# A change to a kernel

A Trainium2 kernel in Tile. Each change is traced through the code before it is run; then its result is given, and at the end why.

## The inputs

From the reference program:

~~~python
D_MODEL = 1024
BATCH = 1
SEQ = 1024
DEPTH = 1
RET_HEADS = 4
RET_DK = 256
RET_DV = 512
RET_CHUNK = 128
RET_QK_W = RET_HEADS * RET_DK
RET_V_W = RET_HEADS * RET_DV
ATT_GROUPS = ((128, 1), (512, 4), (2048, 16))
N_ATT_GROUPS = len(ATT_GROUPS)
ATT_HEADS_PER_GROUP = 4
ATT_HEAD_DIM = 128
ATT_GROUP_W = ATT_HEADS_PER_GROUP * ATT_HEAD_DIM
N_ATT_HEADS = N_ATT_GROUPS * ATT_HEADS_PER_GROUP
REL_BUCKETS = 32
REL_MAX_DIST = 2048
D_FF = 4 * D_MODEL
N_BRANCHES = 2
RMS_EPS = 1e-6
GN_EPS = 1e-5
ROPE_BASE = 10000.0
IN_SIZES = ([RET_QK_W, RET_QK_W, RET_V_W, RET_V_W]
            + [ATT_GROUP_W] * (3 * N_ATT_GROUPS)
            + [D_MODEL] * N_BRANCHES)
IN_COLS = sum(IN_SIZES)
IN_OFFSETS = [sum(IN_SIZES[:i + 1]) for i in range(len(IN_SIZES) - 1)]
kernel_name = "hybrid_retention_dilated_attn_block"
_drawn_inputs = setup_inputs
def setup_inputs(seed: int = 0) -> dict:
    key = jax.random.key(seed)
    ks = jax.random.split(key, 18)
    nrm = jax.random.normal
    f32 = jnp.float32
    return {
        "x": nrm(ks[0], (BATCH, SEQ, D_MODEL), f32),
        "c": nrm(ks[1], (BATCH, D_MODEL), f32),
        "w_ada": nrm(ks[2], (DEPTH, D_MODEL, 6 * D_MODEL), f32) * D_MODEL ** -0.5,
        "b_ada": nrm(ks[3], (DEPTH, 6 * D_MODEL), f32) * 0.02,
        "norm1_g": 1.0 + 0.02 * nrm(ks[4], (DEPTH, D_MODEL), f32),
        "w_in": nrm(ks[5], (DEPTH, D_MODEL, IN_COLS), f32) * D_MODEL ** -0.5,
        "rel_bias": nrm(ks[6], (REL_BUCKETS, N_ATT_HEADS), f32) * 0.5,
        "ret_gn_g": 1.0 + 0.02 * nrm(ks[7], (DEPTH, RET_V_W), f32),
        "ret_gn_b": 0.02 * nrm(ks[8], (DEPTH, RET_V_W), f32),
        "w_ret_out": nrm(ks[9], (DEPTH, RET_V_W, D_MODEL), f32) * RET_V_W ** -0.5,
        "w_att_out": nrm(ks[10], (DEPTH, ATT_GROUP_W, D_MODEL), f32) * ATT_GROUP_W ** -0.5,
        "w_o": nrm(ks[11], (DEPTH, D_MODEL, D_MODEL), f32) * D_MODEL ** -0.5,
        "norm2_g": 1.0 + 0.02 * nrm(ks[12], (DEPTH, D_MODEL), f32),
        "w_ff1": nrm(ks[13], (DEPTH, D_MODEL, D_FF), f32) * D_MODEL ** -0.5,
        "w_ff2": nrm(ks[14], (DEPTH, D_FF, D_MODEL), f32) * D_FF ** -0.5,
        "norm_f_g": 1.0 + 0.02 * nrm(ks[15], (D_MODEL,), f32),
    }
def setup_inputs(seed=0):
    import zlib
    import numpy as np
    out = dict(_drawn_inputs(seed))
    spreads = {}
    factors = {'norm1_g': 5.291,
     'ret_gn_g': 21.418,
     'ret_gn_b': 21.525,
     'norm2_g': 13.749,
     'norm_f_g': 21.063,
     'rel_bias': 14.762}
    for name, (base, spread) in spreads.items():
        noise = np.random.default_rng([zlib.crc32(name.encode()), seed]).standard_normal(out[name].shape)
        drawn = base * np.exp(spread * noise) if base else spread * noise
        out[name] = __import__('jax').numpy.asarray(drawn.astype(out[name].dtype))
    for name, factor in factors.items():
        out[name] = (out[name] * factor).astype(out[name].dtype)
    return out
~~~

## The kernel

This version passes the check below. Parts that the changes do not touch are left out, as marked.

~~~python
import itertools
import math
from contextlib import ExitStack
import numpy as np
import concourse.bass as bass
import concourse.tile as tile
from concourse import mybir
from concourse._compat import with_exitstack
F32 = mybir.dt.float32
F32R = mybir.dt.float32r
AF = mybir.ActivationFunctionType
ALU = mybir.AluOpType
AX = mybir.AxisListType
P = 128
D = 1024
S = 1024
NK = D // P
H = 4
C = 128
NC = S // C
DV = 512
# ... lines 22 to 28 left out
GATES = tuple(i for i in range(16) if not any(i in c for c in COVER))
# ... lines 30 to 34 left out
CS_ONE = 140
CS_MH = 141
CS_W = 149
# ... lines 38 to 43 left out
VC_W = 104
class Steps:
# ... lines 46 to 50 left out
        self.marks.append(sum(len(loads) for loads, _, _ in self.steps))
    def add(self, body, loads=(), manual=False):
        self.steps.append((list(loads), body, manual))
    def run(self, pre):
# ... lines 55 to 62 left out
                raw = self.pool.tile([P, 1024], F32, tag="raw", name=f"raw{i}")
# ... lines 64 to 99 left out
        for s, (loads, body, manual) in enumerate(self.steps):
            prepare(s, len(loads))
            mine = weights_of(s)
            args = [r for r in results[s] if r is not None]
# ... lines 104 to 111 left out
def block_kernel(ctx, tc, io, stop=None, dbg=None):
    nc = tc.nc
    ctx.enter_context(tc.manual_schedule())
    def fv(t):
        return t.bitcast(F32)
    dram = ctx.enter_context(tc.tile_pool(name="dram", bufs=1, space=bass.MemoryType.DRAM))
    cst = ctx.enter_context(tc.tile_pool(name="cst", bufs=1))
    wraw = ctx.enter_context(tc.tile_pool(name="wraw", bufs=3))
    whl = ctx.enter_context(tc.tile_pool(name="whl", bufs=3))
# ... lines 121 to 132 left out
    def ps_s(name, shape=(P, 512)):
        return PS["p"].tile(list(shape), F32, tag="s", bufs=PS["n"], name=name)
    vec = cst.tile([P, VC_W], F32, name="vec")
    ct = cst.tile([P, CS_W], F32, name="ct")
    mods = cst.tile([P, 48], F32, name="mods")
# ... lines 138 to 145 left out
    ones = ct[:, CS_ONE:CS_ONE + 1]
    mhalf = ct[:, CS_MH:CS_MH + 8]
    SH1, SC1, G1, SH2, SC2, G2 = (8 * i for i in range(6))
    steps = Steps(nc, wraw, 3)
    def split_w(raw):
        hi = whl.tile([P, 1024], F32R, tag="wh", name=raw.name + "h")
        lo = whl.tile([P, 1024], F32R, tag="wl", name=raw.name + "l")
# ... lines 153 to 156 left out
    def mm3(outs, w, xs, first, last, skip=False):
        wh, wl = w
        for o, (xh, xl) in zip(outs, xs):
            nc.tensor.matmul(o, wl, xh, start=first, stop=False, skip_group_check=skip)
        for o, (xh, xl) in zip(outs, xs):
            nc.tensor.matmul(o, wh, xl, start=False, stop=False, skip_group_check=skip)
        for o, (xh, xl) in zip(outs, xs):
            nc.tensor.matmul(o, wh, xh, start=False, stop=last, skip_group_check=skip)
    def wk(w, k):
        return w[0][:, k * P:(k + 1) * P], w[1][:, k * P:(k + 1) * P]
    ORDER = ("11", "s1", "s3", "s2", "12", "22", "s4")
    OPERAND = {"11": "11", "12": "21", "s1": "t1", "s2": "t2", "s3": "t3", "22": "t4", "s4": "22"}
    BANK = {"11": 0, "12": 0, "s1": 1, "s4": 1, "s2": 2, "s3": 3, "22": 3}
    class Blocks:
# ... lines 171 to 175 left out
        def prep(self, *items):
            for q, n in items:
                b11, b12 = self.raw[q, 1][:, :512], self.raw[q, 1][:, 512:]
                b21, b22 = self.raw[q, 2][:, :512], self.raw[q, 2][:, 512:]
                if self.low and self.low[:2] == (q, {"s2": "s1", "s4": "s2"}.get(n)):
                    self.flush()
                if n[0] == "s":
                    if n == "s1":
                        self.s[q] = self.sums(f"{self.name}s{q}")
                    src = self.s[q][:, int(n == "s3")]
                    x, y = {"s1": (b21, b22), "s2": (src, b11), "s3": (b21, b11), "s4": (src, b12)}[n]
                    nc.vector.tensor_add(src, x, y)
                else:
                    src = {"11": b11, "12": b12, "22": b22}[n]
                kind = self.slots.pop(0)
                t = self.place(kind, f"{self.name}w{q}{n}")
                nc.scalar.copy(t[:, :512], src)
                self.flush()
                self.low = q, n, t, src
                self.w[q, n] = t, kind
        def flush(self):
            if self.low:
                _, _, t, src = self.low
                self.low = None
                nc.vector.tensor_sub(t[:, 512:], src, fv(t[:, :512]))
        def mm(self, q, n, ms=range(4)):
            if self.low and self.low[:2] == (q, n):
                self.flush()
            bank = BANK[n]
# ... lines 205 to 213 left out
        def post(self, q, n):
# ... lines 215 to 232 left out
        def run(self, items, sums, before=lambda q, n: None, after=lambda q, n: None, ahead=lambda q, n: False,
                rate=lambda q: 9, between=lambda q, n: None):
# ... lines 235 to 250 left out
    r0 = ExitStack()
    right0 = r0.enter_context(tc.tile_pool(name="right0", bufs=1, side="right"))
# ... lines 253 to 260 left out
    decay = right0.tile([P, H * C], F32, name="decay")
    cs = right0.tile([P, 2, S], F32, name="cossin")
    x_ctx = ExitStack()
    xpool = x_ctx.enter_context(tc.tile_pool(name="xpool", bufs=1, reuse_waits="tile"))
    def x4(name, dt=F32):
        return xpool.tile([P, 1024], dt, tag="x", bufs=26, name=name)
    xt, rb1 = [], []
# ... lines 268 to 272 left out
    def ada_load(i):
        early[i] = x4(f"em{i}")
        nc.sync.dma_start(early[i], io["w_ada"][i])
    def rstd_rows(acc, name, pool, meanwhile=None, more=()):
# ... lines 277 to 279 left out
        for i, t in enumerate(accs):
            for b in range(nb):
                nc.tensor.matmul(ss[:, b:b + 1], t[:, b * P:(b + 1) * P], ones, start=i == 0 and (b == 0 or not more),
                                 stop=i + 1 == len(accs), skip_group_check=bool(more))
        if meanwhile:
            meanwhile()
        return rstd_of(ss[:, :nb], name, pool)
    def rstd_of(ss, name, pool):
        nb = ss.shape[1]
        rs = pool.tile([P, 8], F32, tag="rs", bufs=2, name=name + "rs")
        nc.vector.tensor_scalar(rs[:, :nb], ss, 1.0 / D, RMS_EPS, op0=ALU.mult, op1=ALU.add)
        nc.gpsimd.tensor_tensor(rs[:, :nb], rs[:, :nb], mhalf[:, :nb], op=ALU.pow)
        return rs
    def rstd_bcast(rs, b0, nb, name):
        rb = ps_s(name + "rb")
        for b in range(nb):
            nc.tensor.matmul(rb[:, b * P:(b + 1) * P], rs[:, b0 + b:b0 + b + 1].to_broadcast([P, P]),
                             ident, start=True, stop=True)
        return rb[:, :nb * P]
    bs1 = xpool.tile([P, NK], F32, name="bs1")
# ... lines 300 to 308 stand in the diff
        limits = iter(limits)
        first["release"] = lambda: issue(next(limits))
    def late_low(f=None):
        if first["lows"]:
            first["lows"].pop()()
        if f:
            first["lows"].append(f)
    def plain_split(k, ts):
        nc.scalar.mul(hh[k][:, ts], xt[k][:, ts], a1[:, k:k + 1])
    def plain_low(k):
        nc.vector.scalar_tensor_tensor(hl[k], xt[k], a1[:, k:k + 1], fv(hh[k]), op0=ALU.mult, op1=ALU.subtract)
    def scale_mod(k):
        mod1(k, (SC1,))
        nc.vector.scalar_tensor_tensor(a1[:, k:k + 1], mods[:, SC1 + k:SC1 + k + 1], bs1[:, k:k + 1],
                                       vec[:, VC_N1 + k:VC_N1 + k + 1], op0=ALU.add, op1=ALU.mult)
    def shift_mod(k):
        mod1(k, (SH1,))
        sh = mods[:, SH1 + k:SH1 + k + 1]
        nc.vector.tensor_add(sh, sh, vec[:, VC_BADA + SH1 + k:VC_BADA + SH1 + k + 1])
    def h_scale(k, j):
        t = xt[k][:, 512 * j:512 * j + 512]
        nc.vector.scalar_tensor_tensor(t, t, a1[:, k:k + 1], rb1[0][:, 512 * j:512 * j + 512],
                                       op0=ALU.mult, op1=ALU.mult)
    def h_split(k, j):
        ts, sh = slice(512 * j, 512 * j + 512), mods[:, SH1 + k:SH1 + k + 1]
        t, hi, lo = xt[k][:, ts], hh[k][:, ts], hl[k][:, ts]
        nc.scalar.activation(hi, t, AF.Identity, bias=sh)
        late_low(lambda: nc.vector.scalar_tensor_tensor(lo, t, sh, fv(hi), op0=ALU.add, op1=ALU.subtract))
    def bias_rows(g):
        ps = ps_s(f"pb{g}")[:12, :384]
# ... lines 339 to 341 left out
    def bias_out(g):
        nc.sync.dma_start(brow_d[g], bias_cut(rows, g)[:12])
        for a in range(4):
            src = brow_d[g][4 * g + a:4 * g + a + 1]
            nc.sync.dma_start(bias_d[g][a], src.to_broadcast([P, 384]))
# ... lines 347 to 351 left out
    def mod_prep(i):
        def prep(raw):
            nc.vector.scalar_tensor_tensor(raw, raw, 1.0, cb, op0=ALU.mult, op1=ALU.mult,
                                           accum_out=mods[:, i:i + 1])
            nc.vector.tensor_add(mods[:, i:i + 1], mods[:, i:i + 1], vec[:, VC_BADA + i:VC_BADA + i + 1])
# ... lines 357 to 359 left out
    def proj_mm(ps, w, ks=range(NK)):
# ... lines 361 to 384 left out
    R = {}
    def open_ret():
        x_ctx.close()
        R["p"] = ret_ctx.enter_context(tc.tile_pool(name="ret", bufs=1, reuse_waits="tile"))
    def etile(name, dt=F32):
        return R["p"].tile([P, 1024], dt, tag="E", bufs=12, name=name)
    y_d = [dram.tile([P, 4, 2, 512], F32, name=f"y{h}") for h in range(H)]
    yt_d = {n: [dram.tile([P, 2, 512], F32, name=f"y{n}{h}") for h in range(H)] for n in ("t1", "t2", "t3", "t4")}
    YB = ("11", "12", "21", "22")
    WN = ("11", "12", "22", "s1", "s2", "s3", "s4")
    wv_d = {n: [dram.tile([P, 1024], F32, name=f"wrv{n}{j}") for j in range(4)] for n in WN}
# ... lines 396 to 402 stand in the diff
            nc.sync.dma_start(d[n][j], io[src][WB[n], j])
            if n == "s3":
                quarter_sums(d, io[src], j)
    def quarter_sums(d, src, j):
        s1, s2, s3, s4 = (d[f"s{i}"][j] for i in (1, 2, 3, 4))
        def add(out, x):
            nc.gpsimd.dma_start(out, x, accum_op=ALU.add, max_dma_last_dim=8192)
        add(s1, src[3, j])
        add(s3, src[0, j])
        nc.gpsimd.dma_start(s2, s1)
        add(s2, src[0, j])
        nc.gpsimd.dma_start(s4, s2)
        add(s4, src[1, j])
    def gn_signs():
        for i, v in enumerate((VC_GNG, VC_GNB)):
            nc.vector.tensor_copy(gnv[i][:, :16], vec[:, v:v + 16])
            nc.vector.tensor_scalar_mul(gnv[i][:, 16:], vec[:, v:v + 16], -1.0)
    def sums_of(h):
        b11, b12, b21, b22 = (y_d[h][:, i] for i in range(4))
        t1, t2, t3, t4 = (yt_d[n][h] for n in ("t1", "t2", "t3", "t4"))
# ... lines 423 to 438 left out
    v_d = [dram.tile([P, NC, 2, DV], F32, name=f"vd{h}") for h in range(H)]
# ... lines 440 to 444 left out
            t = whl.tile([P, 1024], F32, tag="wl", name="qk01").rearrange("p (a b c) -> p a b c", a=2, b=4)
# ... lines 446 to 453 left out
            v = whl.tile([P, 1024], F32R, tag="wh", name="v00").rearrange("p (a b) -> p a b", a=2)
# ... lines 455 to 459 left out
        src = hd["qk", i]
# ... lines 461 to 465 left out
            t = whl.tile([P, 1024], F32R, tag=("wh", "wl")[i], name=f"j{i}")
# ... lines 467 to 483 left out
        ps = ps_s(f"sT{h}{c}")
# ... lines 485 to 535 left out
    def chunk(h, c, ahead, w=None):
# ... lines 537 to 549 left out
        st, sh, sl = R["state"], R["sh"], R["sl"]
# ... lines 551 to 600 left out
        nc.vector.tensor_scalar(on, po, ba[:, 0:1], gr, op0=ALU.subtract, op1=ALU.mult)
# ... lines 602 to 607 left out
    def wsplit(ap):
        return ap, split_w
    va_d = [dram.tile([S, 512], F32, name=f"vad{g}") for g in range(3)]
    aq_d = {(p, g, a): dram.tile([P, S], F32, name=f"aqd{p}{g}{a}") for p in range(2) for g in range(3) for a in range(2)}
    h12_d = [dram.tile([P, 2, 512], F32, name=f"h12d{m}") for m in range(4)]
    xn, wa = [], []
    def x_load(k):
        xt.append(x4(f"xt{k}"))
# ... lines 616 to 622 stand in the diff
        if len(wa) == kk:
            wa.append([x4(f"wv{kk}"), None, None])
        for cs_ in parts:
            nc.sync.dma_start(wa[kk][0][:, cs_], io["w_av"][kk][:, cs_])
    def wa_split(kk, parts=(slice(0, 1024),)):
        if wa[kk][1] is None:
            wa[kk][1:] = [whl.tile([P, 1024], F32R, tag=t, name=f"wv{kk}{t}") for t in ("wh", "wl")]
# ... lines 630 to 666 stand in the diff
        wh, wl = (fv(t) for t in wa[0][1:])
        plain_low(0)
        nc.vector.tensor_sub(wa[0][2][:, H0], wa[0][0][:, H0], wh[:, H0])
        av = [ps_s(f"av{c}") for c in range(NC)]
        def mms(k, parts, cs_=range(NC)):
            w, ws = wa[k // 2][1:], slice((k % 2) * 512, (k % 2) * 512 + 512)
            for c in cs_:
# ... lines 674 to 691 stand in the diff
                    plain_split(k + 1, ts)
                if k % 2 == 1:
                    wa_split((k + 1) // 2)
# ... lines 695 to 703 stand in the diff
                mms(k, [(hh, 1)])
# ... lines 705 to 777 stand in the diff
            return
        if n == "s1":
            nc.scalar.mul(r2, ps, -1.0)
            return
        if n == "22":
            nc.scalar.mul(r1, ps, -1.0)
        elif n == "s3":
            nc.vector.tensor_sub(r2, r2, ps)
        else:
            nc.vector.tensor_add(r1, r1, ps)
        blk = {"12": "11", "s4": "12", "s3": "22", "22": "21"}[n]
# ... lines 789 to 802 stand in the diff
        for i in range(4):
            dst = va_d[0][2 * C * i:2 * C * (i + 1)].rearrange("(a p) x -> p a x", p=P)
            nc.gpsimd.dma_start(dst, t.rearrange("p (a x) -> p a x", a=2), accum_op=ALU.add)
# ... lines 806 to 898 stand in the diff
        XA["11", m] = hh[2 * m][:, :512], hl[2 * m][:, :512]
        XA["21", m] = hh[2 * m + 1][:, :512], hl[2 * m + 1][:, :512]
        XA["22", m] = hh[2 * m + 1][:, 512:], hl[2 * m + 1][:, 512:]
        XA["t4", m] = hh[2 * m][:, 512:], hl[2 * m][:, 512:]
    def sums_of_h(name, ms=range(4)):
        for m in ms:
            k = 2 * m + 1
            e, o = xt[2 * m], xt[k]
            e0, e1, o0, o1 = e[:, :512], e[:, 512:], o[:, :512], o[:, 512:]
            sh = mods[:, SH1 + k:SH1 + k + 1]
            if name == "t1":
                r = e0
                nc.vector.tensor_sub(r, e0, e1)
            elif name == "t3":
                r = e1
                nc.vector.scalar_tensor_tensor(r, e1, dsh1[:, m:m + 1], o1, op0=ALU.add, op1=ALU.subtract)
            elif name == "t2":
                r = e0
                nc.vector.scalar_tensor_tensor(r, o1, sh, e0, op0=ALU.add, op1=ALU.add)
            else:
                r = o0
                if name == "t4s":
                    nc.vector.scalar_tensor_tensor(r, o0, sh, e0, op0=ALU.add, op1=ALU.subtract)
                    continue
            if name != "t4":
                t = x4(f"xa{name}{m}", F32R)
                XA[name, m] = t[:, :512], t[:, 512:]
            hi, lo = XA[name, m]
            nc.scalar.copy(hi, r)
            late_low(lambda lo=lo, r=r, hi=hi: nc.vector.tensor_sub(lo, r, fv(hi)))
# ... lines 929 to 934 left out
    def a_load(q, part):
        pair = PAIRS[q]
        src = io[{"g": "w_gate2", "a": "w_aq"}.get(pair[0]) or f"w_r{pair[1]}"]
        i = 2 * pair[1] + pair[2] if pair[0] == "a" else pair[-1]
        if q == 0 or q % 2 == 0 and part == 2:
            r = x4(f"wa{q}{part}")
        else:
            r = wraw.tile([P, 1024], F32, tag="raw", name=f"wa{q}{part}")
        nc.sync.dma_start(r, src[2 * i + part - 1])
        BA.raw[q, part] = r
    def a_place(kind, name):
        return x4(name, F32R) if kind == "x" else whl.tile([P, 1024], F32R, tag=kind, name=name)
# ... lines 947 to 954 left out
    def a_out(q, n, x, y=None):
# ... lines 956 to 973 left out
        if n in ("12", "21"):
            if pair[0] == "g":
                dst = gate_d[GATES[2 * pair[1] + i]]
            elif pair[0] == "a":
                dst = aq_d[pair[2], pair[1], i]
# ... lines 979 to 994 left out
    gate_d = [dram.tile([P, S], F32, name=f"gated{i}") for i in range(16)]
    BA = Blocks("qa", XA, ["x"] * 4 + ["wh", "wl"] * 3, lambda kind: True, a_place, a_two, a_temps, a_out)
    def queries_keys(ahead):
        a_load(1, 1)
        a_load(1, 2)
        for _ in range(4):
            copy_block()
        sums = [(q, n) for q in range(NA) for n in ORDER][4:]
        def before(q, n):
            if n == ORDER[0] and q + 2 < NA:
                for part in (1, 2):
                    a_load(q + 2, part)
        turns = []
# ... lines 1008 to 1013 stand in the diff
                next(turns[0], None) or None
            if n == ORDER[-1] and PAIRS[q][0] == "r":
                while turns:
                    drain(turns.pop())
                turns.append(rotate(q))
            if q == NA - 1 and n in ("s1", "s4"):
                v_load(n == "s4")
            if q == NA - 1 and n in ("12", "22"):
                v_w(0, int(n == "22"))
                v_low(0, int(n == "22"))
        BA.run([(q, n) for q in range(NA) for n in ORDER], sums, before, after, lambda q, n: n == "s2", lambda q: 1 if q == 0 else 2)
        while turns:
            drain(turns.pop())
# ... lines 1027 to 1037 stand in the diff
            lo = V["w", i, j] = v_place(i, "l", j)
            nc.sync.dma_start(fv(lo), wv_d[n][2 * hp + j])
    def v_w(i, j):
        lo, hi, sign = V["w", i, j], v_place(i, "h", j), float(VPLAN[VSEQ[i][1]][1])
        nc.scalar.activation(hi, fv(lo), AF.Copy, scale=sign)
        V["w", i, j] = hi, lo
        V["low", i, j] = lo, hi, sign
    def v_low(i, j):
        lo, hi, sign = V.pop(("low", i, j))
        if sign > 0:
            nc.vector.tensor_sub(lo, fv(lo), fv(hi))
        else:
            nc.vector.scalar_tensor_tensor(lo, fv(lo), -1.0, fv(hi), op0=ALU.mult, op1=ALU.subtract)
# ... lines 1051 to 1057 stand in the diff
            xh, xl = (t[:, p * P:p * P + P] for t in XA[x, m])
            wh, wl = (t[:, 512 * (m % 2):512 * (m % 2) + 512] for t in V["w", i, m // 2])
            mm3([V["ps", bank, p]], (xh, xl), [(wh, wl)], new and m == 0, m == 3, True)
# ... lines 1061 to 1070 stand in the diff
            nc.scalar.mul(r2, ps, -1.0)
            return
        t = V["r", p].rearrange("p (a b) -> p a b", a=2)
        if n != "s4" and i > len(VSEQ) - 4:
            t = x4(f"vo{i}{p}", F32R).rearrange("p (a b) -> p a b", a=2)
        elif n != "s4":
            t = wraw.tile([P, 2, DV], F32R, tag="raw", name=f"vo{i}{p}")
        if n == "22":
# ... lines 1079 to 1090 stand in the diff
            if i + 2 <= last:
                v_load(i + 2)
            for p in range(4):
                v_mm(i, p)
# ... lines 1095 to 1100 stand in the diff
                        v_low(i + 1, 0)
                if p == 2 and i < last:
                    v_low(i + 1, 1)
                if i == last - 2 and p == 2:
                    fetch(0)
                if i == last - 2 and p == 3:
                    first["release"]()
                if i == last - 1 and p in (1, 2):
                    jit_qk(p - 1)
                if i == last - 1 and p == 3:
                    ahead(2)
                if i == last and p == 0:
# ... lines 1113 to 1115 left out
        v_post(*V["post"].pop())
# ... lines 1117 to 1121 left out
        R["sh"] = R["p"].tile([P, 2, DV], F32R, name="stateh")
        R["sl"] = R["p"].tile([P, 2, DV], F32R, name="statel")
        banks(False)
    steps.add(first_values, manual=True)
    steps.add(more_values, manual=True)
    steps.add(queries_keys, manual=True)
# ... lines 1128 to 1135 left out
    A = {}
    att_ctx = ExitStack()
    right_ctx = ExitStack()
    def open_att():
        ret_ctx.close()
        r0.close()
        A["r1"] = right_ctx.enter_context(tc.tile_pool(name="right1", bufs=1, side="right", reuse_waits="tile"))
        A["p"] = att_ctx.enter_context(tc.tile_pool(name="att", bufs=1, reuse_waits="tile"))
# ... lines 1144 to 1177 left out
    def bias_load(pair):
        bt = A["p"].tile([P, 1280], F32, tag="bias", name=f"bias{pair}")
        A["bias"] = bt
        for g in range(3):
            for a in range(2):
                src = bias_d[g][2 * pair + a]
                if g < 2:
                    dst = bt[:, 512 * g + 256 * a:512 * g + 256 * a + 256]
                    off, w = 127, 256
                else:
                    dst = bt[:, 1024 + 128 * a:1024 + 128 * a + 128]
# ... lines 1189 to 1197 left out
    def q_prep(pair, g, a):
        def prep(raw):
            hi, lo = ring(f"qh{pair}{g}{a}"), ring(f"ql{pair}{g}{a}")
            nc.scalar.mul(hi, raw, QSCALE)
            nc.vector.scalar_tensor_tensor(lo, raw, QSCALE, fv(hi), op0=ALU.mult, op1=ALU.subtract)
            A["q", g, a] = (hi, lo)
        return prep
    def k_split(pair, g, a, ps):
        hi, lo = ring(f"kh{pair}{g}{a}"), ring(f"kl{pair}{g}{a}")
        src, h_, l_ = by_blocks(ps, g), shaped(hi, g), shaped(lo, g)
# ... lines 1208 to 1215 left out
        for bank in SB[g]:
# ... lines 1217 to 1256 left out
        for blk in range(8):
# ... lines 1258 to 1267 left out
        return bass.AP(tensor=t.tensor, offset=t.offset + 512 * o + 256 * pair, ap=ap)
    def v_tile(pair, g, j, n):
        if g == 0:
            return A["r1"].tile([P, S], F32R, tag="att", bufs=8, name=f"{n}{pair}{g}{j}")
# ... lines 1272 to 1276 left out
    def v_split(pair, g, low=True):
# ... lines 1278 to 1285 left out
        hi, lo = A["v", g, j]
# ... lines 1287 to 1299 left out
        return bass.AP(tensor=t.tensor, offset=t.offset, ap=ap)
# ... lines 1301 to 1339 left out
        for blk in range(8):
# ... lines 1341 to 1394 left out
            ah = A["r1"].tile([P, S], F32R, tag="att", bufs=8, name=f"ah{h}")
            al = A["r1"].tile([P, S], F32R, tag="att", bufs=8, name=f"al{h}")
# ... lines 1397 to 1420 left out
    def weave_pv(main, n, pair, *groups):
        parts, waits = sum(4 * len(PT[g]) for g in groups), 2 * len(groups) + 1
# ... lines 1423 to 1494 left out
                t = A["r1"].tile([P, S], F32, tag="att", bufs=8, name=f"g0{i}s")
# ... lines 1496 to 1525 left out
        ps = ps_mm("gate9")
# ... lines 1527 to 1541 left out
    def open_mh():
        hpool_ctx.close()
        G["mh"] = mh_ctx.enter_context(tc.tile_pool(name="mh", bufs=1, reuse_waits="tile"))
# ... lines 1545 to 1547 left out
        sh = mods[:, SH2:SH2 + NK].rearrange("p (m j) -> p m j", j=2)
# ... lines 1549 to 1551 left out
    def k4_mm(ps, w, f, xs, ks=range(4)):
# ... lines 1553 to 1578 left out
    RPLAN = {"11": ("11", -1, "a"), "s1": ("t1", 1, "c"), "s2": ("t2", 1, "a"), "s4": ("22", 1, "c"),
             "s3": ("t3", -1, "a"), "12": ("21", 1, "b"), "22": ("t4", -1, "a")}
    RSEQ = [(n, c) for n in RPLAN for c in range(2)]
    Q = {"ps": {}, "post": [], "last": [], "todo": []}
# ... lines 1583 to 1623 left out
        return A["r1"].tile([P, 1024], F32R, tag="att", bufs=8, name=name)
    def r_w(i, s):
        lo, hi = Q["w", i, s], r_place(i, "h", s)
# ... lines 1627 to 1631 left out
        bank = RPLAN[n][2]
        new = n in ("11", "s1", "12") and c == 0
        if new and bank != "c":
            Q["ps", bank, p] = ps_s(f"ro{bank}{p}")
        hi, lo = Q["w", i, p // 2]
# ... lines 1637 to 1640 left out
        ps = Q["ps", RPLAN[n][2], p]
# ... lines 1642 to 1648 left out
        dst = {"11": e[:, :512], "12": e[:, :512], "s2": e[:, 512:], "s4": e[:, 512:]}.get(n)
# ... lines 1650 to 1667 left out
            nc.vector.scalar_tensor_tensor(ga, Q["ps", "a", p], -1.0, ga, op0=ALU.mult, op1=ALU.mult)
# ... lines 1669 to 1677 left out
            t = A["r1"].tile([P, S], F32R, tag="att", bufs=8, name=f"m{i}{hf}")
# ... lines 1679 to 1727 left out
    steps.add(ret_out, manual=True)
    def x1_load(f, src=None):
# ... lines 1730 to 1805 left out
            t = wraw.tile([P, 1024], F32, tag="raw", name=f"w1r{q}{part}")
# ... lines 1807 to 1809 left out
        BF.raw[q, part] = t
    def f_place(kind, name):
        if kind[:3] == "att":
            return A["r1"].tile([P, 1024], F32R, tag="att", bufs=8, name=name)
        if kind == "g1":
            return G["p"].tile([P, 1024], F32R, tag="g1", bufs=8, name=name)
        return whl.tile([P, 1024], F32R, tag=kind, name=name)
# ... lines 1817 to 1842 left out
        r = A["r1"].tile([P, 2, 512], F32, tag="att", bufs=8, name=f"as{q}{part}")
# ... lines 1844 to 1854 left out
    def x_split(name, m, src, pool, tag, bufs, k=None):
# ... lines 1856 to 1864 left out
        sh = mods[:, SH2 + k:SH2 + k + 1]
        nc.scalar.activation(hi, src, AF.Identity, bias=sh)
# ... lines 1867 to 1885 left out
        BF.ps[0][0] = t
        BF.mm(1, "12")
        low = None
# ... lines 1889 to 1933 left out
        low = t4(0)
        BF.post(0, "s2")
        low()
        low = t4(1)
        BF.post(1, "s2")
        low()
        low = t4(2)
# ... lines 1941 to 1952 left out
        BF.ps[2][0] = t
# ... lines 1954 to 1987 left out
    PLAN = {"11": (0, "a", "11", 1), "s1": (3, "c", "22", -1), "s2": (4, "a", "12", 1), "s4": (2, "c", "12", 1),
# ... lines 1989 to 1996 left out
                A["r1"].tile([P, S], F32R, tag="att", bufs=8, name=name + "l"))
# ... lines 1998 to 2018 left out
            lo = A["r1"].tile([P, S], F32R, tag="att", bufs=8, name=f"b{i}{j}l")
# ... lines 2020 to 2022 left out
        lo = B["x", i, j]
        hi = G["p"].tile([P, S], F32R, tag="g1", bufs=8, name=f"b{i}{j}h")
# ... lines 2025 to 2040 left out
            nc.vector.tensor_add(src, *{"s1": (b21, b22), "s2": (src, b11), "s4": (src, b12)}[n])
        else:
            src = {"11": b11, "12": b12, "22": b22}[n]
        hi, lo = mh(f"w2h{i}{p}"), mh(f"w2l{i}{p}")
# ... lines 2045 to 2048 left out
        bank = PLAN[n][1]
        if n in ("11", "s1", "12"):
            B["ps", bank, p] = ps_s(f"f2{bank}{i}{p}")
        ps, (wh, wl) = B["ps", bank, p], B["w", i, p]
# ... lines 2053 to 2056 left out
        _, bank, (r, t), sign = PLAN[SEQ[i][1]]
# ... lines 2058 to 2060 left out
        nc.vector.scalar_tensor_tensor(x, B["ps", bank, p], g, x, op0=ALU.mult, op1=ALU.add)
# ... lines 2062 to 2106 left out
        def prep(raw):
            hi, lo = b_tiles(f"a{t}")
            nc.scalar.copy(hi, raw)
            nc.vector.tensor_sub(lo, raw, fv(hi))
            M["a", t] = (hi, lo)
# ... lines 2112 to 2126 left out
        def prep(raw):
            for f in range(2):
                src = raw[:, 512 * f:512 * f + 512]
                hi, lo = mh(f"wlh{j}{f}"), mh(f"wll{j}{f}")
                nc.scalar.copy(hi, src)
                nc.vector.tensor_sub(lo, src, fv(hi))
                WL[2 * j + f] = (hi, lo)
# ... lines 2134 to 2198 left out
    steps.add(ff1, manual=True)
    steps.add(ff2_blocks, manual=True)
# ... lines 2201 to 2237 left out
    kk = 1024 // width
# ... lines 2239 to 2247 left out
    cossin = np.stack([np.cos(ang), np.sin(ang)], axis=1).astype(f)
    cst = np.zeros((P, CS_W), f)
    decay = np.zeros((P, H * C), f)
# ... lines 2251 to 2275 left out
def pack(x, c, w_ada, b_ada, norm1_g, w_in, rel_bias, ret_gn_g, ret_gn_b,
         w_ret_out, w_att_out, w_o, norm2_g, w_ff1, w_ff2, norm_f_g):
    A = np.asarray
# ... lines 2279 to 2314 left out
    arrays, io = {}, {}
    for name, a in packed.items():
        arrays[f"in_{name}_dram"] = a
        io[name] = nc.dram_tensor(f"in_{name}_dram", a.shape, mybir.dt.from_np(a.dtype), kind="ExternalInput").ap()
# ... lines 2319 to 2324 left out
~~~

## The check

Each version is built for the chip and then run in the instruction-level simulator with its race detector on. The run must end, and the outputs must be finite and agree with the reference within bounds. A version can fail by a data race, a semaphore race, a deadlock, NaN or inf, wrong values, a read of memory that it has not written, or a refusal by the build. The simulator fills memory that was never written with NaN and refuses most reads of bytes that still belong to an earlier tile. Tile gives a tile its slot at its first write; tiles of one tag take their slots in the order in which the code first writes them, while other ready work may be reordered; a deadlock over slots is found when the kernel is built.

## Change 1, to the kernel above

~~~diff
--- before.py
+++ after.py
@@ -300,9 +300,7 @@
     rel = xpool.tile([P, 12], F32, name="rel")
     dsh1 = xpool.tile([P, NK // 2], F32, name="dsh1")
     ss1 = xpool.tile([P, NK], F32, name="ss1")
-    rsn = xpool.tile([P, NC], F32, name="rsn")
     first = {"lows": []}
-    rs_d = dram.tile([1, S], F32, name="rsd")
     def bias_cut(t, g):
         return t[0][:, 384 * g:384 * g + 384] if g < 2 else t[1][:, :384]
     def startup(issue, prepare, limits):
@@ -396,7 +394,8 @@
     ws_d = {n: [dram.tile([P, 1024], F32, name=f"wro{n}{j}") for j in range(4)] for n in WN}
     WB = {"s1": 2, "s3": 2, "11": 0, "12": 1, "22": 3}
     copies = [(d, src, n, j) for d, src in ((wv_d, "w_rv"), (ws_d, "w_ret_out"))
-              for ns in (("s1", "s3"), ("11",), ("12",), ("22",)) for j in range(4) for n in ns]
+              for ns in (("s1", "s3"), ("11",), ("12",), ("22",)) for j in range(4) for n in ns
+              if src != "w_rv" or n not in ("11", "12")]
     def copy_block():
         if copies:
             d, src, n, j = copies.pop(0)
@@ -616,7 +615,7 @@
         nc.sync.dma_start(xt[k], io["xT"][k])
     def xn_load(b):
         xn.append(x4(f"xn{b}"))
-        nc.sync.dma_start(xn[b], io["x"].rearrange("c p d -> (c p) d").rearrange("(p b) d -> b p d", b=NC)[b])
+        nc.sync.dma_start(xn[b], io["x"][b])
     def xn_square(b):
         nc.scalar.activation(xn[b], xn[b], AF.Square, accum_out=ss1[:, b:b + 1])
     def wa_load(kk, parts=(slice(0, 1024),)):
@@ -630,37 +629,35 @@
         raw, hi, lo = wa[kk]
         for cs_ in parts:
             nc.scalar.copy(hi[:, cs_], raw[:, cs_])
-            if kk > 0:
-                nc.gpsimd.tensor_sub(lo[:, cs_], raw[:, cs_], fv(hi[:, cs_]))
     def first_values(ahead):
         H0, H1 = slice(0, 512), slice(512, 1024)
+        nc.sync.dma_start(vec, io["vec"])
         nc.sync.dma_start(cb, io["c"].to_broadcast([P, D]))
         nc.scalar.dma_start(rel[:32], io["rel_bias"])
         for g in range(3):
             nc.scalar.dma_start(bias_cut(onehot, g)[:33], io["onehot"][:, 384 * g:384 * g + 384])
-        nc.scalar.dma_start(vec, io["vec"])
-        nc.gpsimd.dma_start(ct, io["cst"])
+        nc.scalar.dma_start(ct, io["cst"])
         nc.vector.memset(rel[32:33], 1.0)
         loads = []
         for k in range(NK):
+            loads += [(xn_load, b) for b in {3: (0, 1, 2), 4: (3, 4), 5: (5,), 6: (6, 7)}.get(k, ())]
             loads += [(ada_load, SC1 + k), (x_load, k)]
             if k == 0:
                 loads.append((wa_load, 0, (H0, H1)))
             if k in (2, 4, 6):
                 loads.append((wa_load, k // 2))
-            loads += [(xn_load, b) for b in {3: (0, 1, 2, 3), 4: (4, 5), 5: (6, 7)}.get(k, ())]
         loads += [(ada_load, SH1 + k) for k in (0, 2, 4, 6)] + [(u_load, 0)]
-        loads += [(ada_load, SH1 + k) for k in (1, 3, 5, 7)]
+        loads += [(ada_load, SH1 + k) for k in (1, 3, 5, 7)] + [(u_load, 1)]
         def more(n):
             for f, *args in [loads.pop(0) for _ in loads[:n]]:
                 f(*args)
         more(17)
         nc.scalar.activation(cb, cb, AF.Silu)
-        wa_split(0, (H0,))
         nc.vector.tensor_scalar_add(bs1, vec[:, VC_BADA + SC1:VC_BADA + SC1 + NK], 1.0)
         for g in range(3):
             bias_rows(g)
         scale_mod(0)
+        wa_split(0, (H0,))
         plain_split(0, H0)
         plain_split(0, H1)
         wa_split(0, (H1,))
@@ -674,18 +671,11 @@
                 for x, j in parts:
                     nc.tensor.matmul(av[c], x[k][:, c * C:(c + 1) * C], w[j][:, ws], start=k == 0 and (x, j) == (hh, 0),
                                      stop=k == NK - 1 and (x, j) == (hl, 0), skip_group_check=True)
+        squares = {2: (0, 1, 2), 3: (3, 4), 4: (5,), 5: (6, 7)}
         for k in range(NK):
-            more((2, 3, 4, 5, 6, 9, 0, 0)[k])
-            for b in {2: (0, 1), 3: (2, 3), 4: (4, 5), 5: (6, 7)}.get(k, ()):
+            more((2, 3, 4, 5, 6, 9, 2, 0)[k])
+            for b in squares.get(k, ()):
                 xn_square(b)
-            if k == 5:
-                rs = rstd_of(ss1, "n1", xpool)
-                rb1.append(x4("rb1"))
-                nc.gpsimd.dma_start(rs_d.rearrange("o (p b) -> (o p) b", b=NC), rs)
-                nc.gpsimd.dma_start(rb1[0], rs_d.to_broadcast([P, S]))
-                for j in (0, 4):
-                    src = bass.AP(tensor=rs_d.tensor, offset=rs_d.offset + P * j, ap=[[1, P], [P, 4]])
-                    nc.gpsimd.dma_start(rsn[:, j:j + 4], src)
             if k + 1 < NK:
                 scale_mod(k + 1)
                 for ts in (H0, H1):
@@ -695,9 +685,12 @@
                 plain_low(k + 1)
                 if k == 0:
                     nc.vector.tensor_sub(wa[0][2][:, H1], wa[0][0][:, H1], wh[:, H1])
-            if k == 6:
-                for m in range(4):
-                    shift_mod(2 * m)
+                if k % 2 == 1:
+                    raw, hi, lo = wa[(k + 1) // 2]
+                    nc.vector.tensor_sub(lo, raw, fv(hi))
+            if k == 5:
+                rs = rstd_of(ss1, "n1", xpool)
+                rb1.append(x4("rb1"))
             if k == 0:
                 mms(k, [(hh, 0)])
                 mms(k, [(hl, 0)])
@@ -705,73 +698,96 @@
             elif k < NK - 1:
                 mms(k, [(hh, 1), (hh, 0)])
                 mms(k, [(hl, 0)])
-            if k == 6:
-                for m in range(4):
-                    h_scale(2 * m, 0)
-                    h_split(2 * m, 0)
-                u_w(0, 0, "pool")
-                u_w(0, 1, "pool")
-                late_low()
+        for m in range(4):
+            shift_mod(2 * m)
+        u_w(0, 0)
+        u_w(0, 1)
+        late_low()
         for c in range(NC):
             mms(NK - 1, [(hh, 1), (hh, 0), (hl, 0)], [c])
             if c % 2 == 0:
                 t = x4(f"avo{c}")
             o = t[:, DV * (c % 2):DV * (c % 2) + DV]
-            nc.scalar.mul(o, av[c], rsn[:, c:c + 1])
+            nc.scalar.mul(o, av[c], rs[:, c:c + 1])
             nc.sync.dma_start(va_d[0][c * C:(c + 1) * C], o)
+            if c in (3, 5):
+                j = (c - 3) // 2
+                nc.scalar.copy(rb1[0][:, 512 * j:512 * j + 512], rstd_bcast(rs, 4 * j, 4, f"n1{j}"))
+            if c == 3:
+                h_scale(0, 0)
+                h_split(0, 0)
+        for m in range(1, 4):
+            h_scale(2 * m, 0)
+            h_split(2 * m, 0)
+        late_low()
     UPLAN = {"11": ("11", 1, "a"), "12": ("21", 1, "b"), "s1": ("t1", 1, "c"), "s2": ("t2", -1, "a"),
              "s4": ("22", 1, "c"), "s3": ("t3", -1, "a"), "22": ("t4", -1, "a")}
-    USEQ = list(UPLAN)
+    USEQ = [("r0", "11"), ("r1", "11"), ("r0", "12"), ("r1", "12")] + [("av", n) for n in UPLAN]
     U = {}
+    m11_d = [dram.tile([P, 4, 512], F32, name=f"m11d{hp}") for hp in range(2)]
     def u_place(i, part, j):
         name = f"uw{part}{i}{j}"
         return whl.tile([P, 1024], F32R, tag="w" + part, name=name) if i % 2 == 0 else x4(name, F32R)
-    def u_raw(dst, blk, j):
-        nc.sync.dma_start(dst, io["w_av2"][("11", "12", "21", "22").index(blk), j])
+    def u_block(i, blk, j):
+        s, b = USEQ[i][0], ("11", "12", "21", "22").index(blk)
+        return io["w_av2"][b, j] if s == "av" else io["w_rv"][b, 2 * int(s[1]) + j]
     def u_load(i):
-        n = USEQ[i]
+        n = USEQ[i][1]
         for j in range(2):
-            if n in ("s1", "s3"):
-                U["sum", n == "s3", j] = t = x4(f"usum{i}{j}")
-                u_raw(t, "21", j)
-        for j in range(2):
-            if i == 0:
-                U["more", i, j] = x4(f"uraw{j}")
+            if i in (1, 7):
+                t = x4(f"ur{i}{j}")
+            elif i in (3, 5, 9):
+                t = whl.tile([P, 1024], F32, tag=("wh", "wl")[j], name=f"ur{i}{j}")
             else:
-                U["more", i, j] = whl.tile([P, 1024], F32, tag=("wh", "wl")[j], name=f"um{i}{j}")
-            u_raw(U["more", i, j], {"s1": "22", "s2": "11", "s4": "12", "s3": "11"}.get(n, n), j)
-    def u_sum(i):
-        for j in range(2):
-            s = U["sum", USEQ[i] == "s3", j]
-            nc.gpsimd.tensor_add(s, s, U["more", i, j])
-    def u_w(i, j, low="dve"):
-        n = USEQ[i]
-        sign = float(UPLAN[n][1])
-        src = U["sum", n == "s3", j] if n[0] == "s" else U["more", i, j]
+                t = wraw.tile([P, 1024], F32, tag="raw", name=f"ur{i}{j}")
+            U["raw", i, j] = t
+            nc.sync.dma_start(t, u_block(i, "21" if n[0] == "s" else n, j))
+    def u_add(i):
+        n = USEQ[i][1]
+        for blk in {"s1": ("22",), "s2": ("22", "11"), "s4": ("11", "12"), "s3": ("11",)}[n]:
+            for j in range(2):
+                if n == "s4":
+                    U["raw", i, j] = U["raw", i - 2, j]
+                nc.gpsimd.dma_start(U["raw", i, j], u_block(i, blk, j), accum_op=ALU.add, max_dma_last_dim=8192)
+    def u_w(i, j):
+        sign, src = float(UPLAN[USEQ[i][1]][1]), U["raw", i, j]
         hi, lo = u_place(i, "h", j), u_place(i, "l", j)
         nc.scalar.activation(hi, src, AF.Copy, scale=sign)
         U["w", i, j] = hi, lo
-        if low == "pool":
-            nc.gpsimd.tensor_sub(lo, src, fv(hi))
-        elif sign > 0:
+        if sign > 0:
             late_low(lambda: nc.vector.tensor_sub(lo, src, fv(hi)))
         else:
             late_low(lambda: nc.vector.scalar_tensor_tensor(lo, src, -1.0, fv(hi), op0=ALU.mult, op1=ALU.subtract))
     def u_mm(i, p, ms=range(4)):
-        n = USEQ[i]
+        s, n = USEQ[i]
         x, _, bank = UPLAN[n]
-        new = n in ("11", "12", "s1")
+        new = n in ("11", "s1") or (s, n) == ("av", "12")
+        bank = s, "a" if s != "av" and n == "12" else bank, p
         if new and ms[0] == 0:
-            U["ps", bank, p] = ps_s(f"u{bank}{p}")
+            U["ps", bank] = ps_s("u" + "".join(map(str, bank)))
         for m in ms:
             xh, xl = (t[:, p * P:p * P + P] for t in XA[x, m])
             wh, wl = (t[:, 512 * (m % 2):512 * (m % 2) + 512] for t in U["w", i, m // 2])
-            mm3([U["ps", bank, p]], (xh, xl), [(wh, wl)], new and m == 0, m == 3, True)
+            mm3([U["ps", bank]], (xh, xl), [(wh, wl)], new and m == 0, m == 3, True)
     def u_post(i, p):
-        n = USEQ[i]
-        ps = U["ps", UPLAN[n][2], p]
+        s, n = USEQ[i]
+        if s != "av":
+            ps, hp = U["ps", (s, "a", p)], int(s[1])
+            if n == "11":
+                if p % 2 == 0:
+                    U["m", s] = x4(f"um{s}{p}")
+                t = U["m", s][:, 512 * (p % 2):512 * (p % 2) + 512]
+                nc.scalar.copy(t, ps)
+                nc.sync.dma_start(m11_d[hp][:, p], t)
+                return
+            t = x4(f"uo{s}{p}", F32R).rearrange("p (a b) -> p a b", a=2)
+            nc.scalar.copy(t[:, 0], ps)
+            nc.vector.tensor_sub(t[:, 1], ps, fv(t[:, 0]))
+            nc.sync.dma_start(v_d[2 * hp][:, p], fv(t))
+            return
+        ps = U["ps", (s, UPLAN[n][2], p)]
         if n == "11":
-            U["r", p] = wraw.tile([P, 1024], F32, tag="raw", name=f"ur{p}") if p < 3 else x4(f"ur{p}")
+            U["r", p] = x4(f"ur{p}")
         r1, r2 = (U["r", p][:, 512 * j:512 * j + 512] for j in range(2))
         if n in ("11", "s2"):
             nc.scalar.copy(r1, ps)
@@ -789,14 +805,14 @@
         c = p + 4 * (int(blk[1]) - 1)
         nc.sync.dma_start(va_d[int(blk[0])][c * C:(c + 1) * C], r2 if n == "s3" else r1)
     def shift_rows(k):
-        t = wa[k // 2][0][:, 512 * (k % 2):512 * (k % 2) + 512]
-        nc.gpsimd.tensor_scalar_mul(t, t, mods[:, SH1 + k:SH1 + k + 1])
-    def shift_sum(kk):
-        nc.gpsimd.tensor_add(wa[0][0], wa[0][0], wa[kk][0])
+        t, sh = wa[k // 2][0][:, 512 * (k % 2):512 * (k % 2) + 512], mods[:, SH1 + k:SH1 + k + 1]
+        if k == 0:
+            nc.vector.tensor_scalar_mul(decay, t, sh)
+        else:
+            nc.vector.scalar_tensor_tensor(decay, t, sh, decay, op0=ALU.mult, op1=ALU.add)
     def shift_out():
         ps = ps_s("shw")
-        for j in range(2):
-            nc.tensor.matmul(ps, ones.to_broadcast([P, P]), wa[0][0][:, 512 * j:512 * j + 512], start=j == 0, stop=j == 1)
+        nc.tensor.matmul(ps, ones.to_broadcast([P, P]), decay, start=True, stop=True)
         t = x4("shw")
         for j in range(2):
             nc.scalar.copy(t[:, 512 * j:512 * j + 512], ps)
@@ -806,93 +822,81 @@
     def more_values(ahead):
         last = len(USEQ) - 1
         post = []
-        for i, n in enumerate(USEQ):
+        def ready(*fs):
+            for f, *args in fs:
+                f(*args)
+        for i, (s, n) in enumerate(USEQ):
+            if i in (0, 1, 2, 3, 8):
+                u_load(i + 2)
+            for k in {4: (6, 7), 5: (9,), 6: (8,)}.get(i, ()):
+                if k != 8:
+                    u_load(k)
+                u_add(k)
             if i == 0:
-                u_load(1)
-            if n == "11":
+                for m in range(4):
+                    for p in range(4):
+                        u_mm(0, p, [m])
                 u_w(1, 0)
                 u_w(1, 1)
                 for m in range(4):
-                    u_mm(0, 0, [m])
-                    u_mm(0, 1, [m])
-                    u_mm(0, 2, [m])
-                    u_mm(0, 3, [m])
-                    for k in range(2 * m + 1, 2 * m + 2):
-                        shift_mod(k)
-                        h_scale(k, 0)
-                        h_split(k, 0)
-                        shift_rows(k - 1)
+                    shift_mod(2 * m + 1)
                 late_low()
-                u_load(2)
-                for p in range(4):
-                    u_post(0, p)
+                for m in range(4):
+                    shift_rows(2 * m)
+                post = [(0, p) for p in range(4)]
                 sh = mods[:, SH1:SH1 + NK].rearrange("p (m j) -> p m j", j=2)
                 nc.vector.tensor_sub(dsh1, sh[:, :, 0], sh[:, :, 1])
-                for m in range(4):
-                    h_scale(2 * m, 1)
-                u_sum(2)
-                for k in (1, 3, 5, 7):
-                    shift_rows(k)
-                for kk in (1, 2, 3):
-                    shift_sum(kk)
-                for g in range(3):
-                    bias_out(g)
                 continue
             for p in range(4):
                 u_mm(i, p)
-                if post:
-                    u_post(*post.pop())
+                while post:
+                    u_post(*post.pop(0))
                 post.append((i, p))
-                if p == 0 and n[0] != "2" and USEQ[i + 1][0] == "s" and i > 1:
-                    u_sum(i + 1)
-                if p == 1 and i + 2 <= last:
-                    u_load(i + 2)
-                if n == "12":
+                if i == 1:
+                    h_scale(2 * p + 1, 0)
+                    h_split(2 * p + 1, 0)
+                elif i == 2:
+                    h_scale(2 * p, 1)
+                    shift_rows(2 * p + 1)
+                elif i == 3:
                     sums_of_h("t1", [p])
-                    if p > 1:
-                        u_w(2, p - 2)
-                    if p == 3:
-                        late_low()
-                        for m in range(4):
-                            h_scale(2 * m + 1, 1)
-                elif n == "s1":
+                elif i == 4:
+                    h_scale(2 * p + 1, 1)
+                elif i == 5:
                     sums_of_h("t2", [p])
-                    if p > 1:
-                        u_w(3, p - 2)
-                    if p == 3:
-                        late_low()
-                elif n == "s2":
+                elif i == 6:
                     h_split(2 * p + 1, 1)
-                    if p > 1:
-                        u_w(4, p - 2)
+                    sums_of_h("t4s", [p])
+                elif i == 7:
                     h_split(2 * p, 1)
-                    sums_of_h("t4s", [p])
-                    if p == 3:
-                        late_low()
+                    sums_of_h("t3", [p - 1] if 0 < p < 3 else [2, 3] if p else [])
+                elif i == 8:
+                    if p == 0:
                         for m in range(4):
                             nc.sync.dma_start(h12_d[m][:, 0], fv(hh[2 * m][:, 512:]))
                             nc.sync.dma_start(h12_d[m][:, 1], fv(hl[2 * m][:, 512:]))
-                elif n == "s4":
-                    sums_of_h("t3", [p])
-                    if p > 1:
-                        u_w(5, p - 2)
+                    if p > 0:
+                        sums_of_h("t4", [p - 1])
+                elif i == 9:
+                    if p == 0:
+                        sums_of_h("t4", [3])
+                        nc.sync.dma_start(cs, io["cossin"])
+                    if p == 1:
+                        late_low()
+                        a_load(0, 1)
+                        a_load(0, 2)
+                elif i == last:
+                    BA.prep((0, ORDER[p]))
+                if i < last and p > 1:
+                    u_w(i + 1, p - 2)
                     if p == 3:
                         late_low()
-                        nc.sync.dma_start(cs, io["cossin"])
-                        nc.sync.dma_start(decay, io["decay"])
-                        a_load(0, 1)
-                        a_load(0, 2)
-                elif n == "s3":
-                    sums_of_h("t4", [p])
-                    if p > 1:
-                        u_w(6, p - 2)
-                    if p == 3:
-                        late_low()
-                        shift_out()
-                elif n == "22":
-                    BA.prep((0, ORDER[p]))
-                    if p == 3:
-                        BA.flush()
+                if i == 2 and p == 3:
+                    for g in range(3):
+                        bias_out(g)
+                if i == last and p == 0:
+                    shift_out()
+        BA.flush()
         u_post(*post.pop())
     XA = {}
     for m in range(4):
@@ -1008,6 +1012,8 @@
         def after(q, n):
             if q == 0 and n == "22":
                 gn_signs()
+            if q == 0 and n == "22":
+                nc.sync.dma_start(decay, io["decay"])
             if n in ("s1", "s2", "12"):
                 copy_block()
             if turns:
@@ -1027,11 +1033,11 @@
         values(ahead)
     VPLAN = {"11": ("11", 1, "a"), "12": ("21", 1, "b"), "s1": ("t1", 1, "c"), "s2": ("t2", -1, "a"),
              "s3": ("t3", -1, "a"), "22": ("t4", -1, "a"), "s4": ("22", 1, "c")}
-    VSEQ = [(hp, n) for hp in range(2) for n in VPLAN]
+    VSEQ = [(hp, n) for hp in range(2) for n in VPLAN if n not in ("11", "12")]
     V = {"post": []}
     def v_place(i, part, j):
         name = f"vw{part}{i}{j}"
-        return whl.tile([P, 1024], F32R, tag="w" + part, name=name) if i % 3 == 1 and i < 13 else x4(name, F32R)
+        return whl.tile([P, 1024], F32R, tag="w" + part, name=name) if i % 3 == 1 else x4(name, F32R)
     def v_load(i):
         hp, n = VSEQ[i]
         for j in range(2):
@@ -1051,7 +1057,7 @@
     def v_mm(i, p):
         hp, n = VSEQ[i]
         x, _, bank = VPLAN[n]
-        new = n in ("11", "12", "s1")
+        new = n == "s1"
         if new:
             V["ps", bank, p] = ps_s(f"v{bank}{hp}{p}")
         for m in range(4):
@@ -1061,10 +1067,10 @@
     def v_post(i, p):
         hp, n = VSEQ[i]
         ps = V["ps", VPLAN[n][2], p]
-        if n == "11":
+        if n == "s1":
             V["r", p] = x4(f"vr{hp}{p}", F32R)
         r1, r2 = (fv(V["r", p])[:, 512 * j:512 * j + 512] for j in range(2))
-        if n in ("11", "s2"):
+        if n == "s2":
             nc.scalar.copy(r1, ps)
             return
         if n == "s1":
@@ -1079,12 +1085,18 @@
             nc.scalar.mul(t[:, 0], ps, -1.0)
             nc.vector.scalar_tensor_tensor(t[:, 1], ps, -1.0, fv(t[:, 0]), op0=ALU.mult, op1=ALU.subtract)
         else:
-            src, dst = {"12": (r1, r1), "s3": (r2, r2), "s4": (r1, r2)}[n]
+            src, dst = {"s3": (r2, r2), "s4": (r1, r2)}[n]
             (nc.vector.tensor_sub if n == "s3" else nc.vector.tensor_add)(dst, src, ps)
             nc.scalar.copy(t[:, 0], dst)
             nc.vector.tensor_sub(t[:, 1], dst, fv(t[:, 0]))
-        blk = {"12": "11", "s4": "12", "s3": "22", "22": "21"}[n]
+        blk = {"s4": "12", "s3": "22", "22": "21"}[n]
         nc.sync.dma_start(v_d[2 * hp + int(blk[0]) - 1][:, p + 4 * (int(blk[1]) - 1)], fv(t))
+    def v_base(hp, p):
+        if p % 2 == 0:
+            V["m", hp] = x4(f"vm{hp}{p}")
+            nc.sync.dma_start(V["m", hp].rearrange("p (a b) -> p a b", a=2), m11_d[hp][:, p:p + 2])
+        V["ps", "a", p] = ps_s(f"va{hp}{p}")
+        nc.scalar.copy(V["ps", "a", p], V["m", hp][:, 512 * (p % 2):512 * (p % 2) + 512])
     def values(ahead):
         last = len(VSEQ) - 1
         for i, (hp, n) in enumerate(VSEQ):
@@ -1095,6 +1107,10 @@
                 if V["post"]:
                     v_post(*V["post"].pop())
                 V["post"].append((i, p))
+                if n == "s1" and p > 0:
+                    v_base(hp, p - 1)
+                if n == "s2" and p == 0:
+                    v_base(hp, 3)
                 if p < 2 and i < last:
                     v_w(i + 1, p)
                     if p:
~~~

### Trace

1. The diff, hunk by hunk.
- `rsn` and DRAM `rs_d` go.
- `copies` drops `w_rv` "11" and "12".
- `xn_load` reads `io["x"][b]`.
- The GpSimd low halves of `wa` move to VectorE.
- The `ct`/`vec` queues, the load order and the squares change.
- The rstd broadcast moves from DRAM to PSUM.
- `USEQ` grows to 11 items: `r0`/`r1` blocks 11 and 12, then seven for `av`.
- New DRAM `m11_d`; raw blocks in tags `raw`, `wh`, `wl`, `x`; sums by accumulating DMA.
- `shift_rows` sums into `decay`; `more_values` is rescheduled; the `decay` load moves.
- `VSEQ` falls to 10 items, and `v_base` seeds PSUM from `m11_d`.

2. Load counts. The list is 3 (k=0), 2, 3, 5, 5, 3, 5, 2 = 28, then 4 `ada`, `u_load(0)`, 4 `ada`, `u_load(1)` = 38. `more(17)` then 2, 3, 4, 5, 6, 9 gives cumulative 19, 22, 26, 31, 37, 38. Step k=0 needs x1 (item 5). Step k=2 squares xn0..2 (items 9-11). Step k=5 squares xn6 and xn7 (items 22, 23). `wa_split(3)` at k=5 needs item 26. Each read therefore has a load before it.

3. Tag `x` (26 slots) at the end of k=5's loads: 8 `xt`, 4 `wa`, 8 shift `em`, `em` for SC 6 and 7, xn6 and xn7, and two `ur1` make 26, without `rows` and `onehot`, whose placing is left out. Could `ur1` wait on a later reader? At exactly 26 it would not; with more tiles live it waits for readers such as the squares of xn6 and xn7, which do not need `ur1`. `rb1` is first written at c==3, after the squares and `shift_mod(2*m)`.

4. Norm. Row b*128+p now has its square sum in `ss1[p, b]`, so `rs[:, c:c+1]` scales chunk c's rows directly. `rstd_bcast` forms column j from `rs[j]` through `ident`, chunks 0-3 at c==3 and 4-7 at c==5. `h_scale(..., 0)` reads only columns 0-511, written before it at c==3. Does the ninth PSUM tile find a bank? With eight banks (the count is not printed), `av[0]` has been read by `nc.scalar.mul(o, av[c], rs[:, c:c + 1])` by then. `h_split(0, 0)` overwrites `hh[0]`, but the remaining matmuls use k=7 only.

5. PSUM in `more_values`. i=0 takes 4 tiles and i=1 takes 4. i=2 and i=3 accumulate into them, since `new` is false for ("r0","12"). `u_post(0, p)` runs at i=1 p=0, reading block 11 before i=2 adds to it. At i=4 p=0 the r0 tiles have all been posted. At i=6, c0 needs b0's bank, posted at i=5 p=1. `shift_out` comes when only bank a is live. No later instruction has to free a bank that an earlier one needs.

6. Raw blocks. Is raw[6] overwritten before its last read? `U["raw", i, j] = U["raw", i - 2, j]` with i=8 adds blocks 11 and 12 at the top of i=6. `u_w(6, ...)` ran at i=5 p=2,3 and its low half was flushed by `late_low()` at p==3. Sums: s1=21+22, s2=21+22+11, s4 all four, s3=21+11, as before. Loads happen for 2, 3, 4, 5 (i=0..3), 6, 7 (i=4), 9 (i=5), 10 (i=8); none is missing. In tag `raw` at most four tiles overlap in code order, and each older pair is read before the next pair's load.

7. Tags `wh`/`wl` (3 each). `uw0` takes two while `wa[3]` holds one; `ur3` follows `wa[3]`; `uw2` follows `uw0` after i=0's matmuls; `ur5` follows `ur3`, split at i=2. The pattern repeats to `uw10` at i=9. This closes.

8. Tag `x` in the middle. i=5: 8 `xt`, 4 t1, 4 t2, 2 `ur7`, 4 `uw5`, 4 `ur` = 26. i=7: 24 plus t3 tiles; t3[0] and t3[1] fill 26. t3[2] needs `xt[0]`, whose last reader is t3[0]'s low half, popped by `h_split(4, 1)` at p=2. t3[3] needs `xt[2]`, whose low half is popped by `u_w(8, 0)`. The expression with `[2, 3]` at p=3 thus fits.

9. Operand order. t1 overwrites e0 after block 11 is split; t2 needs o1, scaled at i=4; t4s follows t2; `h_split(2p,1)` precedes t3 overwriting e1; `h12_d` is stored at i=8 p=0 before t4 rewrites those halves. "21" is split at i=1, used at i=2.

10. `decay` as scratch. Does anything else live there? `shift_rows(0)` writes it at i=0, `shift_out` reads it at i=last, and the load waits for q==0 "22". `bias_out`, which reads `rows`, moves from i=0 to i==2. The lines that place `rows` are left out, so an overlap with `decay` cannot be shown.

11. `values`. `v_base(hp, 0..2)` run at s1 p=1..3 and the fourth at s2 p=0 after `v_mm(i, 0)`, which needs only seed 0. s2's matmuls have start False onto a ScalarE-written bank. The Trainium skill's PSUM page says ScalarE writes leave the written bits alone and a later matmul without the first flag adds only where the bit is set. Are the bits set? Every visible earlier tenant from `u_mm` on is a [128, 512] group, and those set every column; hp=1 follows hp=0's full banks. BA's outputs lie partly in omitted lines. The bits therefore look set, so the seeds should be added to.

12. Removed "11" and "12" in `values`: r2=-c from s1, r1=a at s2, 22 from s3, 21 from 22, 12 from s4. Block 11 comes from `v_d[2 * hp][:, p]` in `u_post`. `wv_d` "11"/"12" have no visible reader left. x at i=5: 12 t, 8 weights, 4 `vr`, 2 `vm` = 26.

13. Weighing. No printed line yields a fault. The riskiest new access is the seeded accumulation in `v_mm`, closed by the full-width groups that used the banks before; the unseen placing of `rows` comes second. A pass is forecast; failing that, wrong values.

Verdict before the run: it passes the check (chance of passing: 69 in 100).

### Result

The version passed the check. It also gave the right result on a Trainium2 chip.

## Why change 1 passed

A near version produced NaN or inf:

~~~text
NonfiniteError: vad2_215 has 49152 nan elements, 37.5%
~~~

From that version to this one:

~~~diff
--- before.py
+++ after.py
@@ -735,5 +735,5 @@
         n = USEQ[i][1]
         for j in range(2):
-            if i == 1:
+            if i in (1, 7):
                 t = x4(f"ur{i}{j}")
             elif i in (3, 5, 9):
@@ -742,12 +742,12 @@
                 t = wraw.tile([P, 1024], F32, tag="raw", name=f"ur{i}{j}")
             U["raw", i, j] = t
-            nc.sync.dma_start(t, u_block(i, "21" if n in ("s1", "s3") else n, j))
+            nc.sync.dma_start(t, u_block(i, "21" if n[0] == "s" else n, j))
     def u_add(i):
         n = USEQ[i][1]
-        for j in range(2):
-            if n in ("s2", "s4"):
-                U["raw", i, j] = U["raw", i - 1, j]
-            nc.gpsimd.dma_start(U["raw", i, j], u_block(i, {"s1": "22", "s2": "11", "s4": "12", "s3": "11"}[n], j),
-                                accum_op=ALU.add, max_dma_last_dim=8192)
+        for blk in {"s1": ("22",), "s2": ("22", "11"), "s4": ("11", "12"), "s3": ("11",)}[n]:
+            for j in range(2):
+                if n == "s4":
+                    U["raw", i, j] = U["raw", i - 2, j]
+                nc.gpsimd.dma_start(U["raw", i, j], u_block(i, blk, j), accum_op=ALU.add, max_dma_last_dim=8192)
     def u_w(i, j):
         sign, src = float(UPLAN[USEQ[i][1]][1]), U["raw", i, j]
@@ -829,12 +829,8 @@
             if i in (0, 1, 2, 3, 8):
                 u_load(i + 2)
-            if i == 4:
-                u_load(6)
-                u_add(6)
-            if i == 5:
-                u_load(9)
-                u_add(9)
-            if i in (6, 7):
-                u_add(i + 1)
+            for k in {4: (6, 7), 5: (9,), 6: (8,)}.get(i, ()):
+                if k != 8:
+                    u_load(k)
+                u_add(k)
             if i == 0:
                 for m in range(4):
@@ -854,7 +850,5 @@
             for p in range(4):
                 u_mm(i, p)
-                if i == 1:
-                    u_post(*post.pop(0))
-                elif post:
+                while post:
                     u_post(*post.pop(0))
                 post.append((i, p))
@@ -876,5 +870,5 @@
                 elif i == 7:
                     h_split(2 * p, 1)
-                    sums_of_h("t3", [p])
+                    sums_of_h("t3", [p - 1] if 0 < p < 3 else [2, 3] if p else [])
                 elif i == 8:
                     if p == 0:
~~~

The easiest place to break was the deferred posting in `more_values`. Item 0 leaves four posts waiting through `post = [(0, p) for p in range(4)]`, and each later `u_mm` adds one. After the loop, `u_post(*post.pop())` posts just one entry. So the backlog has to shrink to one, and `while post:` does that: it clears all four at i=1, p=0, then one per turn.

The near version popped exactly one entry per turn, at i=1 and under `elif post:` afterwards. Entries total 4 + 10 × 4 = 44 and pops 40, so (10,0) to (10,3) are left. The final `post.pop()` takes the last, (10,3). Item 10 is `("av", "22")`, stored as block `"21"` in `va_d[2]` at chunks c = p. Chunks 0, 1 and 2 are therefore never written: 384 of 1024 rows, 37.5%, the message's share. 49152 is 192 × 256, so likely a read of 256 columns in half of the rows. The message names `vad2`, not the missing store.

The rule comes from the code (pushes against pops) and from the checker filling unwritten memory with NaN. The same diff also changed the raw-sum tiles and the `t3` order; no run tests those alone.

The trace in hindsight. No step reached the deciding count: step 5 notes that the item-0 posts run at i=1, p=0, but for bank reuse, and nowhere are pushes set against pops or the single post after the loop. The pass was forecast without closing the main risk.

Too loose, though not false as an upper bound: step 6, "at most four tiles overlap in code order". Each `raw` pair's last read comes before the next pair's load in code order, so two are live; the tag has `bufs=3`.

The pass settles step 11's doubt about the bits under the `v_base` seeds for these runs, simulator and chip. Steps 10 and 11 rested partly on left-out lines (`rows`, the outputs of `BA`), step 4 on an unprinted bank count.

To carry over. When a change defers work through a list that is drained inside a loop, count pushes against pops and check that what remains at the end equals what the code after the loop handles.
